# A change to a kernel

A Trainium2 kernel in raw Bass. Each change is traced through the code before it is run; then its result is given, and at the end why.

## The inputs

From the reference program:

~~~python
D_MODEL = 1024
BATCH = 1
SEQ = 1024
DEPTH = 1
DEC_BATCH = 8
DEC_SEQ = 8
PAST_LEN = 1024
PAGE_SIZE = 128
HEAD_DIM = 64
MIX_WIDTH = D_MODEL
N_HEADS = MIX_WIDTH // HEAD_DIM
H_A = N_HEADS // 2
R_A = 4
G_A = H_A // R_A
H_B = N_HEADS - H_A
ROT_DIM = HEAD_DIM // 4
ROPE_THETA = 500000.0
CMP_STRIDE = 16
CMP_LEN = 2 * CMP_STRIDE
CMP_HID = 2 * HEAD_DIM
SLC_BLK = 64
SLC_TOP = 16
N_LOCAL = 2
FORCE_BONUS = 1.0e4
WIN_A = 512
DIL_PAIRS = ((128, 1), (512, 4), (2048, 16))
DIL_MAX = 2048
Q_BLK = 128
WIN_PAD = -(-WIN_A // Q_BLK) * Q_BLK
CONV_W = 3
D_FF = ((8 * D_MODEL // 3 + 255) // 256) * 256
EPS = 1e-6
TINY = 1e-30
SCALE = HEAD_DIM ** -0.5
SPLITS = (H_A * HEAD_DIM, 2 * G_A * HEAD_DIM, 2 * G_A * HEAD_DIM, 2 * G_A * HEAD_DIM, 3 * H_A, H_B * HEAD_DIM, 2 * H_B * HEAD_DIM)
IN_DIM = sum(SPLITS)
kernel_name = 'hybrid_nsa_dilated_convglu_step'
~~~

The reference program's inputs, by name, type and shape:

~~~text
x_prompt: float32 [1, 1024, 1024]
x_sample: float32 [8, 8, 1024]
cache_cmp: float32 [80, 128, 2, 2, 64]
cache_slc: float32 [80, 128, 2, 2, 64]
state_win: float32 [8, 512, 2, 2, 64]
state_dil: float32 [8, 1024, 2, 8, 64]
state_conv: float32 [8, 2, 2816]
page_table: int32 [8, 8]
g_attn: float32 [1024]
w_in: float32 [1024, 2840]
gq_a: float32 [64]
gk_cmp: float32 [64]
gk_slc: float32 [64]
gk_win: float32 [64]
gq_b: float32 [64]
gk_b: float32 [64]
pe_cmp_k: float32 [32, 64]
w1_cmp_k: float32 [2048, 128]
w2_cmp_k: float32 [128, 64]
pe_cmp_v: float32 [32, 64]
w1_cmp_v: float32 [2048, 128]
w2_cmp_v: float32 [128, 64]
w_o: float32 [1024, 1024]
g_ffn: float32 [1024]
w_gate: float32 [1024, 2816]
w_up: float32 [1024, 2816]
conv_w: float32 [3, 2816]
conv_b: float32 [2816]
w_down: float32 [2816, 1024]
~~~

## The kernel

This version passes the check below. Parts that the changes do not touch are left out, as marked.

~~~python
from contextlib import ExitStack
import numpy as np
import concourse.bass as bass
from concourse import mybir
F32 = mybir.dt.float32
F32R = mybir.dt.float32r
I32 = mybir.dt.int32
U32 = mybir.dt.uint32
ALU = mybir.AluOpType
ACT = mybir.ActivationFunctionType
AX = mybir.AxisListType.X
P = 128
D = 1024
SEQ = 1024
DB = 8
DT = 8
PAST = 1024
NS = DB * DT
E = 64
HA = 8
HB = 8
GA = 2
RA = HA // GA
ROT = 16
# ... lines 25 to 28 left out
PAGES = PAST // PAGE
# ... lines 30 to 33 left out
NCMP = PAST // CMP_STRIDE - 1
KC = D // P
TILES = SEQ // P
# ... lines 37 to 42 left out
        self.eng, self.sem, self.n, self.i, self.per = eng, sem, 0, None, 0
# ... lines 44 to 49 left out
    def enter(self, i, per, first=0):
# ... lines 51 to 75 left out
    src = t["state_win"][:, DT:WIN].rearrange("b s c g e -> b (s c g e)").rearrange("b (p n) -> b p n", p=rows // 8)
# ... lines 77 to 80 left out
def project(nc, t, o, scratch, const, pages):
    with ExitStack() as ctx:
        sb = lambda name, shape, dt=F32: ctx.enter_context(nc.sbuf_tensor(name, shape, dt))
        ps = lambda name, shape: ctx.enter_context(nc.psum_tensor(name, shape, F32))
        sem = lambda name: ctx.enter_context(nc.semaphore(name))
        ident = const.ident
# ... lines 87 to 140 left out
        def loop_tiles(eng, body, chain=None, per=0):
# ... lines 142 to 313 left out
        def _(dve):
# ... lines 315 to 345 left out
            for G, (name, c0, wd, heads, grow) in enumerate(GROUPS):
                def tile(i, k, G=G, heads=heads, wd=wd, grow=grow):
# ... lines 348 to 362 left out
                    if G + 1 < NG and k == 1:
# ... lines 364 to 366 left out
                        nc.vector.tensor_tensor(w_lo[(G + 1) % 2][:, cs, 0:w], raw[:, cs, 0:w], w_hi[(G + 1) % 2][:, cs, 0:w].bitcast(F32),
                                                ALU.subtract).then_inc(w_lo_done, 1)
                    if heads is not None:
# ... lines 370 to 375 left out
                        if grow[1] - grow[0] == 1 and a == 2:
                            for b in range(2):
                                ins = nc.vector.tensor_tensor(zv[:, b], zv[:, b], gv[:, 0].to_broadcast([r, h, E]), ALU.mult)
# ... lines 379 to 388 left out
                        for b in range(a):
# ... lines 390 to 394 left out
                            ins = nc.vector.tensor_tensor(vb[:, :, 8:16], v[:, :, 0:8], bc(ct[:, 24:32], 8), ALU.mult)
# ... lines 396 to 398 left out
                        for b, (v, va, vb) in enumerate(n_ops):
                            ins = nc.vector.tensor_tensor(v[:, :, 0:ROT], va, vb, ALU.add)
                            if b == a - 1:
                                ins.then_inc(z_done, 1)
                loop_tiles(dve, tile, chain, per=8 if heads is not None else 0)
def dil_bias(delta):
    mult = sum(((delta >= 0) & (delta <= w) & (delta % d == 0)).astype(np.float64) for w, d in ((128, 1), (512, 4), (2048, 16)))
    return np.where(mult > 0, -np.log(np.maximum(mult, 1.0)), BIG).astype(np.float32)
NBLK = PAST // SLC_BLK
# ... lines 408 to 416 left out
S_BLK = S_ZERO + NS
# ... lines 418 to 429 left out
def tables():
# ... lines 431 to 452 left out
    blocks = np.tile(np.arange(NBLK)[None, :], (P, 1))
# ... lines 454 to 459 left out
    sample = np.concatenate([s_dil, n_dil[:, NS - DT:], s_win, n_causal[:, NS - DT:], s_zero, blocks, overlap, same, n_dil, n_causal], 1)
# ... lines 461 to 464 left out
    sb = lambda name, shape: ctx.enter_context(nc.sbuf_tensor(name, shape, F32))
    k = Bag()
    k.ident = sb("k_ident", [P, P])
# ... lines 468 to 472 left out
    sb = lambda name, shape: ctx.enter_context(nc.sbuf_tensor(name, shape, F32, side="right"))
# ... lines 474 to 486 left out
        sb = lambda name, shape, dt: ctx.enter_context(nc.sbuf_tensor(name, shape, dt, side="right"))
        self.first = sb("k_first", [P, 2 * PAGES * 2 * P], F32)
# ... lines 489 to 501 left out
        src = t["cache_cmp"].rearrange("b (l p) c g e -> (b l) (p c g e)", l=LANES)
        n = 2 * m + i
        nc.gpsimd.indirect_dma_start(self.rows(m, i), None, src, bass.IndirectOffsetOnAxis(self.index[:, n:n + 1], 0)).then_inc(self.rows_in[m % 2], 16)
class Held:
    def __init__(self, nc, ctx):
        self.kv = ctx.enter_context(nc.sbuf_tensor("a_kv_nat", [P, 2, TILES, 2, E], F32, side="right"))
# ... lines 508 to 510 left out
def attention_buffers(nc, ctx, held):
    sb = lambda name, shape, dt=F32: ctx.enter_context(nc.sbuf_tensor(name, shape, dt))
    sem = lambda name: ctx.enter_context(nc.semaphore(name))
# ... lines 514 to 525 left out
    b.kv_nat = held.kv
# ... lines 527 to 530 left out
    b.kv_in = [sem(f"a_kv_in{k}") for k in range(2)]
# ... lines 532 to 534 left out
class Loader:
    def __init__(self, sp, t, o, scratch, b):
        self.sp, self.t, self.b = sp, t, b
# ... lines 538 to 542 left out
        src = (self.qb if p < HB else self.qa)[:, :, p % 8 * E:(p % 8 + 1) * E]
        self.sp.dma_start(self.b.q_nat[:, p % 2], src).then_inc(self.b.q_in[p % 2], 16)
    def kv(self, m):
        for c in range(2):
# ... lines 547 to 551 left out
            self.sp.dma_start(self.b.kv_nat[:, m % 2, :, c, :], src).then_inc(self.b.kv_in[m % 2], 16)
# ... lines 553 to 561 left out
def prepare(nc, t, o, scratch, const, b, pages):
    ident, w1, w2, peT = const.ident, const.w1, const.w2, const.peT
# ... lines 564 to 566 left out
    with ExitStack() as ctx:
        sb = lambda name, shape, dt=F32: ctx.enter_context(nc.sbuf_tensor(name, shape, dt))
        sem = lambda name: ctx.enter_context(nc.semaphore(name))
# ... lines 570 to 579 left out
        turned = [ctx.enter_context(nc.psum_tensor(f"c_turned{k}", [P, 512], F32)) for k in range(TURNS)]
        hidden = [[ctx.enter_context(nc.psum_tensor(f"c_hidden{k}{g}", [P, 512], F32)) for g in range(GA)] for k in range(2)]
        prompt_out = turned[TURNS - 1]
        hid_at = lambda m, c, g: hidden[m % 2][g][:, c * 256:c * 256 + parts(m) * NS].rearrange("p (b n) -> p b n", n=NS)[:, :, 0:NCMP]
        small = ctx.enter_context(nc.psum_tensor("c_small", [P, 512], F32))
# ... lines 585 to 589 left out
        pe_done, pe_copied, hid_done, hid_read, tanh_in, tanh_done, gelu_done, kv_done, kv_read, kv_out, gates_up, zeroed, vchain = (
# ... lines 591 to 593 left out
        def parts(m):
# ... lines 595 to 633 left out
        def _(pool):
            nc.gpsimd.memset(b.bd_dil[:], 0.0).then_inc(zeroed, 1)
            nc.gpsimd.memset(b.bd_nsa[:], 0.0).then_inc(zeroed, 1)
            pool.wait_ge(t_filled, new + 2)
            nc.gpsimd.memset(kv, 0.0).then_inc(zeroed, 1)
# ... lines 639 to 761 left out
        def _(dve):
# ... lines 763 to 765 left out
            for x in range(2):
                ins = copy(bias_rows[0:1, :, x, :], hidden[0][x][0:1, :].rearrange("p (c n) -> p c n", c=2)[:, :, 0:P])
            ins.then_inc(bias_copied, 1)
            for n in range(0, len(chunks_of(0)), 2):
                take(dve, copy, 0, n)
            dve.wait_ge(zeroed, 2)
            dve.wait_ge(t_filled, new + 1)
            bank = new % TURNS
            for g in range(2):
                hp = slice(g * E, (g + 1) * E)
                for a in range(4):
                    ins = copy(b.bd_dil[hp, :, a, g * DT:(g + 1) * DT], turned[bank][hp, a * NS:(a + 1) * NS].rearrange("p (b t) -> p b t", t=DT))
            ins.then_inc(t_evac[bank], 1)
            dve.wait_ge(t_filled, new + 2)
            bank = (new + 1) % TURNS
            for g in range(2):
                hp = slice(g * E, (g + 1) * E)
                for r in range(RA):
                    ins = copy(b.bd_nsa[hp, :, (g * RA + r) * DT:(g * RA + r + 1) * DT], turned[bank][hp, r * NS:(r + 1) * NS].rearrange("p (b t) -> p b t", t=DT))
            ins.then_inc(t_evac[bank], 1)
# ... lines 786 to 795 left out
            def kv_out_of(m):
                dve.wait_ge(kv_done, m + 1)
                copy(b.kc_T[:, 2 * m:2 * m + 2, 0:NCMP], small[:, 0:P].rearrange("p (b n) -> p b n", n=NS)[:, :, 0:NCMP])
                ins = copy(b.vc[0:NCMP, 2 * m:2 * m + 2, :], small[0:NCMP, P:3 * P].rearrange("p (b n) -> p b n", n=P))
                if m == PROMPT:
                    dve.wait_ge(zeroed, 3)
                    ins = copy(kv[0:NCMP].rearrange("p c g e -> p (c g e)"), prompt_out[0:NCMP, 0:4 * E])
                ins.then_inc(kv_read, 1)
            for m in range(JOBS):
# ... lines 805 to 808 left out
                for c in range(2):
                    for g in range(GA):
                        ins = nc.vector.tensor_scalar(h[:, c, nb * g:nb * (g + 1), 0:NCMP], hid_at(m, c, g), pe_bias[:, c:c + 1], None, ALU.add)
                ins.then_inc(hid_read, 1)
# ... lines 813 to 818 left out
                nc.vector.tensor_tensor(y, y, x, ALU.mult).then_inc(tanh_in, 1)
# ... lines 820 to 824 left out
                nc.vector.tensor_tensor(y, y, x, ALU.mult).then_inc(gelu_done, 1)
            kv_out_of(JOBS - 1)
ORDER_D = [("d", 7), ("d", 6), ("d", 1), ("d", 0), ("sd", 0), ("d", 5), ("d", 4), ("d", 3), ("d", 2)]
ORDER_N = [("l", 7), ("l", 6), ("c", 0), ("w", 7), ("w", 6), ("sc", 0), ("l", 1), ("l", 0), ("w", 1), ("w", 0), ("l", 5), ("l", 4), ("w", 5), ("w", 4),
           ("sl", 0), ("l", 3), ("l", 2), ("w", 3), ("w", 2), ("sw", 0)]
ND, NN = len(ORDER_D), len(ORDER_N)
PASSES = HB + HA
UNITS = [(k, p, j) for p in range(PASSES) for k, j in (ORDER_D if p < HB else ORDER_N)]
NU = len(UNITS)
UNIT = {u: n for n, u in enumerate(UNITS)}
LAG_T, LAG_V = 3, 4
# ... lines 836 to 846 left out
def slot_of(m):
    return m % 2 if m < HB else {8: 2, 9: 0, 10: 1, 11: 3}[m]
# ... lines 849 to 892 left out
def prompt_chunks(u):
    kind, p, j = UNITS[u]
    if kind == "c":
        return 2
    a, z = key_blocks(kind, j)
    return -(-(z - a) // 4)
def chunk_plan(turn):
    chunk, parts = {}, {}
    def add(*key):
        chunk[key] = len(chunk)
    for s in range(-1, STAGES):
        if 0 <= s < NU and UNITS[s][0] == "sl":
            add("new", s)
        u = s - LAG_T
        if 0 <= u < NU:
            kind = UNITS[u][0]
# ... lines 909 to 915 stand in the diff
        for e in turn[s]:
            add(*e)
        u = s - LAG_V
        if 0 <= u < NU and UNITS[u][0] in ("sd", "sc", "sl", "sw"):
            add("pv", u)
    return chunk, parts
def by_act(e):
    if e[0] == "Q" and e[1] > HB:
        return True
# ... lines 925 to 930 stand in the diff
        taken[eng][key] = len(taken[eng]) + 1
    for s in range(-1, STAGES):
        kind = lambda lag: UNITS[s - lag][0] if 0 <= s - lag < NU else ""
        if kind(0) == "sl":
            add("v", "new", s)
        u = s - LAG_T
# ... lines 937 to 943 stand in the diff
            add("a" if kind(LAG_V) == "sd" else "v", "pv", s - LAG_V)
    return {key: (eng, n) for eng in "av" for key, n in taken[eng].items()}
def score_banks():
    def width(u):
        kind, p, j = UNITS[u]
        if kind in "dlw":
# ... lines 950 to 953 left out
    for u in range(NU):
        n = -(-width(u) // 512)
        first = min(range(3 - n + 1), key=lambda x: (max(used[x:x + n]), x))
# ... lines 957 to 961 left out
    for u, (kind, p, j) in enumerate(UNITS):
        if kind in "dlw" and j % 2 == 0:
# ... lines 964 to 967 left out
RING = 4
# ... lines 969 to 973 left out
WIDTH = {"sd": SDW, "sc": NCMP, "sl": PAST + NS, "sw": SWW}
def attend(nc, t, o, scratch, const, b, past_out, held):
    ident, masks, smask = const.ident, const.masks, const.smask
    turn_at, split_at = work_plan()
    CH, PART = chunk_plan(turn_at)
    OUT = emptying_plan(turn_at)
    AT = {c: key for key, c in CH.items()}
    JOB, TOTAL = pv_jobs()
# ... lines 982 to 1001 stand in the diff
        pS = sb("l_pS", [P, PS_ALL])
        so = sb("l_so", [P, P])
        nmin = sb("l_nmin", [P, E_SLOTS])
        nmin2 = sb("l_nmin2", [NS, 1])
        total = sb("l_total", [P, E_SLOTS])
        rtot = sb("l_rtot", [P, E_SLOTS])
        c_min = sb("l_c_min", [P, TILES])
        c_sum = sb("l_c_sum", [P, TILES])
# ... lines 1010 to 1019 left out
        S_AT, S_PRIOR = score_banks()
        s_ps = lambda u: s_all[:, S_AT[u] * 512:min(S_AT[u] * 512 + 1024, 3 * 512)]
        t_ps = [ctx.enter_context(nc.psum_tensor(f"l_t{k}", [P, 512], F32)) for k in range(RING)]
        o_ps = ctx.enter_context(nc.psum_tensor("l_o", [P, 512], F32))
        s_filled, masked, exped, rt_ready, normed = (sem("l_" + x) for x in ("s_filled", "masked", "exped", "rt_ready", "normed"))
# ... lines 1025 to 1031 stand in the diff
        acc_out = [sem(f"l_acc_out{k}") for k in range(2)]
        win_out, oT_out = sem("l_win_out"), sem("l_oT_out")
        block = ctx.enter_context(nc.Block())
        waited = {}
        def need(eng, event, value):
            if waited.get((id(eng), id(event)), 0) < value:
                waited[id(eng), id(event)] = value
                eng.wait_ge(event, value)
        def filled(eng, *key):
            need(eng, t_filled, CH[key] + 1)
# ... lines 1042 to 1051 left out
        def last_job(m):
            if m < HB:
                return JOB["d", m, 2]
            return JOB["l" if m % 2 == 0 else "w", HB + RA * ((m - HB) // 2) + RA - 1, 2]
        last_score = lambda m: UNIT["d", m, 2] if m < HB else UNIT["l" if m % 2 == 0 else "w", HB + RA * ((m - HB) // 2) + RA - 1, 2]
        BEFORE = {m: max([x for x in range(m) if slot_of(x) == slot_of(m)], default=None) for m in range(12)}
# ... lines 1058 to 1063 left out
        sample = lambda u: UNITS[u][0][0] == "s"
# ... lines 1065 to 1068 left out
        def _(sp):
# ... lines 1070 to 1088 left out
            for s in stages():
                p, at = pass_at(s)
                for j, cols in ((4, slice(0, SEQ // 2)), (2, slice(SEQ // 2, SEQ))):
                    if s == UNIT["d", HB - 1, j] + 1:
                        done(sp, masked, s - 1)
                        sp.dma_start(masks[:, cols], t["masks"][:, M_SLC + cols.start:M_SLC + cols.stop]).then_inc(mask_in, 16)
                for kind, n in split_at[s - 1] if s >= 0 else ():
                    if kind == "Q" and n + 2 < PASSES:
                        sp.wait_ge(q_lo, n + 1)
# ... lines 1098 to 1104 stand in the diff
                        filled(sp, *e)
                        if e[1] + 1 < HB:
                            ld.kd(e[1] + 1, 0)
                        else:
                            load_k(0)
                    if e[0] == "ksw" and e[2] == 2 and e[1] + 1 < PASSES:
                        filled(sp, *e)
                        load_k(e[1] + 1 - HB)
                u = unit_at(s, LAG_V)
                if u is not None and sample(u):
                    kind, q, _ = UNITS[u]
                    if kind == "sd" and q + 1 < HB:
                        filled(sp, "pv", u)
                        ld.kd(q + 1, 1)
                    if kind == "sl" and q + 1 < PASSES:
                        filled(sp, "pv", u)
                        load_v(q + 1 - HB)
                    if kind == "sw" and q + 1 < PASSES:
# ... lines 1123 to 1129 stand in the diff
                if s == base(HB):
                    load_v(0)
                    load_wv(0)
                if p > 0 and at == LAG_V + 1:
# ... lines 1134 to 1138 left out
            emptied(sp, ("pv", UNIT["sw", PASSES - 1, 0]))
            sp.dma_start(scratch["oT"], oT_s[:]).then_inc(oT_out, 16)
            for k in range(2):
                sp.wait_ge(acc_out[k], 16 * (PASSES // 2))
            sp.wait_ge(oT_out, 16)
            sp.wait_ge(win_out, 16)
# ... lines 1145 to 1153 stand in the diff
                    nc.gpsimd.tensor_tensor(q_split[:, :, E:2 * E], b.q_nat[:, n % 2], q_split[:, :, 0:E].bitcast(F32), ALU.subtract).then_inc(q_lo, 1)
                elif kind == "K":
# ... lines 1156 to 1164 stand in the diff
                    nc.gpsimd.tensor_tensor(vc_split[:, n, E:2 * E], b.kvc_nat[:, n, 1, :], vc_split[:, n, 0:E].bitcast(F32), ALU.subtract).then_inc(c_lo, 1)
            def norm(u):
                kind, p, j = UNITS[u]
                k = u % E_SLOTS
                done(pool, rt_ready, u)
                if kind == "c":
                    e = e_ring[:, k, 0:TILES * NS].rearrange("p (a n) -> p a n", n=NS)
                    nc.gpsimd.tensor_tensor(e, e, c_sum[:].unsqueeze(2).to_broadcast([P, TILES, NS]), ALU.mult).then_inc(normed, 1)
                    return
                if sample(u):
                    r, w = ROWS[kind], WIDTH[kind]
                    e, rt = e_ring[0:r, k, 0:w], rtot[0:r, k:k + 1]
                    if kind == "sd":
                        nc.gpsimd.tensor_scalar(e, e, rt, 1.0, ALU.mult, ALU.mult).then_inc(normed, 1)
                    elif kind == "sc":
                        ch.step(nc.gpsimd.tensor_scalar(e_ring[0:r, k, NS:NS + w], e, rt, b.gate_s[:, sample_of(p), 0:1], ALU.mult, ALU.mult))
                        nc.gpsimd.tensor_scalar(e, e, rt, 1.0, ALU.mult, ALU.mult).then_inc(normed, 1)
                    else:
                        g = 1 if kind == "sl" else 2
                        nc.gpsimd.tensor_scalar(e, e, rt, b.gate_s[:, sample_of(p), g:g + 1], ALU.mult, ALU.mult).then_inc(normed, 1)
# ... lines 1185 to 1188 left out
                nc.gpsimd.tensor_scalar(e, e, rtot[:, k:k + 1], g, ALU.mult, ALU.mult).then_inc(normed, 1)
            for s in stages():
# ... lines 1191 to 1195 left out
                if u is not None and UNITS[u][0] == "c":
                    done(pool, masked, u)
                    e = e_ring[:, u % E_SLOTS, 0:TILES * NS].rearrange("p (a n) -> p a n", n=NS)
                    nc.gpsimd.tensor_tensor(e, e, c_min[:].unsqueeze(2).to_broadcast([P, TILES, NS]), ALU.subtract).then_inc(c_shifted, 1)
                for kind, n in split_at[s]:
                    split(kind, n)
                if at == 0 and 0 < p < HB:
                    done(pool, masked, UNIT["sd", p - 1, 0])
                    x = S_ND + NS - DT - p * DT
                    nc.gpsimd.tensor_copy(smask[:, KDW:SDW], smask[:, x:x + NS]).then_inc(tails, 1)
                if at == 0 and p > HB:
                    done(pool, masked, UNIT["sw", p - 1, 0])
                    x = S_NC + NS - DT - (p - HB) * DT
# ... lines 1209 to 1216 stand in the diff
                c = CH[key]
                if c >= RING:
                    emptied(pe, AT[c - RING])
                return t_ps[c % RING]
            def qk(u):
                kind, p, j = UNITS[u]
# ... lines 1223 to 1265 left out
            def tr(u):
# ... lines 1267 to 1269 left out
                if kind in "dlw":
                    a, z = key_blocks(kind, j)
                    blocks = list(range(z - 1, a - 1, -1))
# ... lines 1273 to 1297 left out
            def pv(u):
                kind, p, j = UNITS[u]
                i = sample_of(p)
                if kind in "dlw":
                    if j % 2:
                        return
                    n, m = JOB[kind, p, j], load_of(kind, p)
# ... lines 1305 to 1312 stand in the diff
                        if g:
                            need(pe, o_free, g)
                    else:
# ... lines 1316 to 1326 stand in the diff
                    return
                emptied(pe, *(("tr", u, q) for q in range(1 if kind == "sc" else 2)))
                dst = ring("pv", u)
                at = PS_AT[kind]
                def groups(lhs, rhs, first, last):
                    for g in range(GA):
                        ins = nc.tensor.matmul(dst[g * E:(g + 1) * E, 0:RA * DT], lhs[:, g * E:(g + 1) * E], rhs[:, g * RA * DT:(g + 1) * RA * DT],
                                               start=first, stop=last)
# ... lines 1335 to 1416 left out
        def copy_out(eng, copy, e):
# ... lines 1418 to 1437 left out
            else:
                if p == HB:
                    done(eng, s_filled, UNIT["sd", HB - 1, 0])
                else:
                    done(eng, s_filled, UNIT["sl" if e[2] < 2 else "sw", p - 1, 0])
                dst, src = (ks_T[:, e[2] * 512:(e[2] + 1) * 512] if e[2] < 2 else kw_T), src[:]
            copy(dst, src).then_inc(taken[OUT[e][0]], 1)
        def probs_at(u, n):
            kind, p, j = UNITS[u]
# ... lines 1447 to 1452 stand in the diff
            if kind == "sc":
                return [(pS[0:NCMP, at:at + 2 * NS], 2 * NS, NCMP)]
            if kind == "sd":
                if n == 0:
                    return [(pS[:, at:at + 512], 512, P)]
                return [(pS[:, at + 512:at + KD * P + P], 3 * P, P)]
            m = 8 if kind == "sl" else 4
# ... lines 1460 to 1472 left out
        def _(act):
            copy = lambda dst, src: nc.scalar.activation(dst, src, ACT.Copy)
            def split(kind, n):
                if kind == "Q":
                    need(act, b.q_in[n % 2], 16 * (n // 2 + 1))
                    if n > 0:
                        filled(act, "Q", n - 1, 1)
                    copy(q_split[:, :, 0:E], b.q_nat[:, n % 2]).then_inc(q_hi, 1)
                elif kind == "K":
                    need(act, b.kv_in[n % 2], 32 * (n // 2 + 1))
                    if n > 0:
# ... lines 1484 to 1497 stand in the diff
                    copy(vc_split[:, n, 0:E], b.kvc_nat[:, n, 1, :]).then_inc(c_hi, 1)
            def exp(u):
                kind, p, j = UNITS[u]
                k = u % E_SLOTS
                if kind != "c":
                    done(act, masked, u)
                else:
                    need(act, c_shifted, p - HB + 1)
                    e = e_ring[:, k, 0:TILES * NS]
                    nc.scalar.activation(e, e, ACT.Exp, scale=-1.0).then_inc(exped, 1)
                    return
                if sample(u):
                    r, w = ROWS[kind], WIDTH[kind]
                else:
                    a, z = key_blocks(kind, j)
                    r, w = P, (z - a) * P
# ... lines 1514 to 1530 stand in the diff
            for s in stages():
                u = unit_at(s, 1)
                if u is not None:
# ... lines 1534 to 1541 stand in the diff
                        dst, w, r = sample_probs(u, 0)[0]
                        copy(dst, t_ps[CH["tr", u, 0] % RING][0:r, 0:w]).then_inc(taken["a"], 1)
                for e in turn_at[s]:
                    if by_act(e):
                        copy_out(act, copy, e)
                u = unit_at(s, LAG_V)
                if u is not None and UNITS[u][0] == "sd":
# ... lines 1549 to 1551 left out
                    copy(so[:], t_ps[CH["pv", u] % RING][:, 0:P]).then_inc(taken["a"], 1)
# ... lines 1553 to 1556 left out
                if u is not None and UNITS[u][0] in "dw" and UNITS[u][2] % 2 == 0:
# ... lines 1558 to 1561 left out
                    copy(o_low[:], o_ps[E:2 * E, 0:2 * P]).then_inc(o_copied, 1)
        @block.vector
        def _(dve):
# ... lines 1565 to 1568 left out
            def low(u):
# ... lines 1570 to 1587 left out
                elif kind == "sl":
# ... lines 1589 to 1594 left out
                    mask(e_ring[0:r, k, PAST:PAST + NS], t_ps[c % RING][0:r, 0:NS], smask[0:r, x:x + NS], nmin2[:]).then_inc(taken["v"], 1)
# ... lines 1596 to 1606 left out
            def ratio(u):
# ... lines 1608 to 1610 left out
                if kind == "c":
                    e3 = e_ring[:, k, 0:TILES * NS].rearrange("p (a n) -> p a n", n=NS)
                    if p > HB:
                        done(dve, normed, UNIT["c", p - 1, 0])
                    ch.step(nc.vector.reduce_sum(c_sum[:], e3, AX))
                    ch.step(nc.vector.tensor_scalar(c_sum[:], c_sum[:], TINY, None, ALU.max))
                    ch.step(nc.vector.reciprocal(c_sum[:], c_sum[:]))
                    g = b.gate_p[:, :, 3 * (p - HB):3 * (p - HB) + 1].rearrange("p a c -> p (a c)")
                    nc.vector.tensor_tensor(c_sum[:], c_sum[:], g, ALU.mult).then_inc(rt_ready, 1)
                    return
# ... lines 1621 to 1639 stand in the diff
                for n in range(1 if kind == "sc" else 2):
                    if n == 0 and kind in ("sl", "sd"):
                        continue
                    c = CH["tr", u, n]
                    filled(dve, "tr", u, n)
                    if kind == "sd" and n == 1:
                        copy(pS[:, 512:KD * P], t_ps[c % RING][:, 0:2 * P])
                        copy(pS[0:NS, KD * P:KD * P + P], t_ps[c % RING][0:NS, 2 * P:3 * P]).then_inc(taken["v"], 1)
                        continue
                    dst, w, r = sample_probs(u, n)[0]
                    copy(dst, t_ps[c % RING][0:r, 0:w]).then_inc(taken["v"], 1)
            def out_sample(u):
# ... lines 1652 to 1657 left out
                if kind == "sc":
                    ins = copy(oa_s[:], v)
                elif kind == "sl":
                    ins = nc.vector.tensor_tensor(oa_s[:], v, oa_s[:], ALU.add)
                else:
                    ins = nc.vector.tensor_tensor(oT_s[:, 0:4, i * DT:(i + 1) * DT], v.rearrange("p (a c) -> p a c", c=DT),
                                                  oa_s[:].rearrange("p (a c) -> p a c", c=DT), ALU.add)
                ins.then_inc(taken["v"], 1)
            def choose(e):
# ... lines 1667 to 1670 left out
                if kind == "ot":
                    for g in range(2):
                        hp = slice(g * E, (g + 1) * E)
                        ins = copy(oT_s[hp, 4:8, p * DT:(p + 1) * DT], src[hp, 0:P].rearrange("p (a q) -> p a q", q=32)[:, :, g * DT:(g + 1) * DT])
                    ins.then_inc(taken["v"], 1)
                elif kind == "sel1":
                    copy(sel[:, 0, :], src[0:NS, 0:NBLK]).then_inc(taken["v"], 1)
                else:
                    copy(sel[:, 1, :], src[0:NS, 0:NBLK]).then_inc(taken["v"], 1)
                    emptied(dve, e)
                    free = slice(1, NBLK - 1)
                    blk = smask[0:NS, S_BLK:S_BLK + NBLK]
# ... lines 1683 to 1687 left out
            for s in stages():
                u = unit_at(s, 0)
                if u is not None:
                    low(u)
                u = unit_at(s, 1)
                if u is not None:
                    ratio(u)
                u = unit_at(s, LAG_T)
# ... lines 1696 to 1703 stand in the diff
                    elif not by_act(e):
                        copy_out(dve, copy, e)
                u = unit_at(s, LAG_V)
                if u is not None and UNITS[u][0] in ("sc", "sl", "sw"):
                    out_sample(u)
                u = unit_at(s, LAG_V + 1)
                if u is not None and UNITS[u][0] in "dw" and UNITS[u][2] % 2 == 0:
# ... lines 1711 to 1715 left out
                    nc.vector.tensor_tensor(acc[p % 2 * E:(p % 2 + 1) * E, j * P:(j + 2) * P], o_ps[0:E, 0:2 * P], o_low[:], ALU.add).then_inc(o_free, 1)
CHUNKS = DFF // P
PAIRS = CHUNKS // 2
CONV_W = 3
HALF = D // 2
# ... lines 1721 to 1724 left out
def finish(nc, t, o, scratch, past_out, held):
    with ExitStack() as ctx:
        sem = lambda name: ctx.enter_context(nc.semaphore(name))
        ps = lambda name, shape: ctx.enter_context(nc.psum_tensor(name, shape, F32))
        sb = lambda name, shape, dt=F32: ctx.enter_context(nc.sbuf_tensor(name, shape, dt))
        ident = sb("f_ident", [P, P])
# ... lines 1731 to 1750 left out
        sb = lambda name, shape, dt=F32: ctx.enter_context(nc.sbuf_tensor(name, shape, dt))
# ... lines 1752 to 1769 left out
        py = [ps(f"o_py{k}", [P, D]) for k in range(3)]
# ... lines 1771 to 1783 left out
        (taps_in, state_in, state_turned, past_done, wd_in, gu_hi_done, gu_lo_done, wd_hi_done, wd_lo_done, filled, copied,
         convolved, silu_done, g_made, g_hi_done, g_lo_done, d_filled, d_added, vchain, zeroed, kept_turned, kept_rows, y_out,
         s_filled, s_copied, passed) = (
            sem("m_" + n) for n in ("taps_in state_in state_turned past_done wd_in gu_hi_done gu_lo_done wd_hi_done wd_lo_done filled "
# ... lines 1788 to 1802 left out
        DOWN = [*range(0, 8), 16, 17, *range(8, 16)]
# ... lines 1804 to 1814 left out
        def _(sp):
# ... lines 1816 to 1820 left out
            sp.dma_start(ident[:], t["ident"]).then_inc(const_in, 16)
# ... lines 1822 to 1880 left out
        def _(pool):
            nc.gpsimd.memset(epst[:], EPS).then_inc(eps_set, 1)
            pool.wait_ge(y_filled, STEPS)
            nc.gpsimd.memset(ext[:, 0:CONV_W - 1], 0.0).then_inc(zeroed, 1)
        @block.tensor
        def _(pe):
            o_products = ((o_hi, w_hi), (o_hi, w_lo), (o_lo, w_hi))
            def product(n, c, half, j, first, final):
                r = tile_rows(n)
                a, w = o_products[j]
                hs = slice(half * HALF, (half + 1) * HALF)
# ... lines 1892 to 1928 left out
            def part(i, q):
# ... lines 1930 to 1940 left out
                last.then_inc(filled, 1)
# ... lines 1942 to 1951 left out
            def turn_s(i, k):
# ... lines 1953 to 1956 left out
                last.then_inc(filled, 1)
            def down(i, units):
                for d in units:
                    tile, half = DOWN[d] // 2, DOWN[d] % 2
                    r = P if tile < TILES else NS
                    tok, hs = slice(tile * P, tile * P + r), slice(half * HALF, (half + 1) * HALF)
# ... lines 1963 to 2001 left out
        def _(act):
# ... lines 2003 to 2051 left out
            act.wait_ge(zeroed, 1)
            act.wait_ge(past_done, 1)
            def body(i, first, last):
                for q in range(NP):
# ... lines 2056 to 2062 left out
                    act.wait_ge(filled, i * NP + (q + 1))
                    nc.scalar.activation(c, a, ACT.Identity, bias=taps[:, 2 * i + k, 3:4], scale=taps[:, 2 * i + k, 2:3])
                    if q % 3 < 2:
                        ins = nc.scalar.activation(ext[:, CONV_W - 1 + t0:CONV_W - 1 + t0 + w], a, ACT.Copy)
                    else:
                        nc.scalar.activation(ext_s[:, :, 0:CONV_W - 1], past[:, chunk_in(i, k), :].rearrange("p a (b w) -> p (a b) w", w=CONV_W - 1), ACT.Copy)
                        ins = nc.scalar.activation(ext_s[:, :, CONV_W - 1:], a.rearrange("p (b s) -> p b s", s=DT), ACT.Copy)
                    ins.then_inc(copied, 1)
# ... lines 2071 to 2095 left out
        def _(dve):
            def split_o(n):
                r = tile_rows(n)
                dve.wait_ge(o_hi_done, n + 1)
                nc.vector.tensor_tensor(o_lo[:, n % 2, :, 0:r], rows[:, n % 2, :, 0:r], o_hi[:, n % 2, :, 0:r].bitcast(F32), ALU.subtract).then_inc(o_lo_done, 1)
            def split_h(n):
                r, tok = tile_rows(n), tokens(n)
                dve.wait_ge(h_hi_done, n + 1)
                nc.vector.tensor_tensor(h_lo[:, :, tok], chunks(ph[:])[:, :, 0:r], h_hi[:, :, tok].bitcast(F32), ALU.subtract).then_inc(h_lo_done, 1)
            def add_x(n):
# ... lines 2106 to 2108 left out
                nc.vector.tensor_tensor(x[0:r, n, :], py[n % 3][0:r, :], x[0:r, n, :], ALU.add).then_inc(y_added, 1)
# ... lines 2110 to 2112 left out
                nc.vector.scalar_tensor_tensor(out=hn[0:r, n % 2, :], in0=x[0:r, n, :], scalar=rroot[0:r, k], in1=gain[0:r, :],
                                               op0=ALU.mult, op1=ALU.mult).then_inc(h_ready, 1)
            def split_gu(i, k, m):
                dve.wait_ge(gu_hi_done, i * 4 + 2 * k + {GATE: 1, UP: 2}[m])
                nc.vector.tensor_tensor(gu_lo[k][:, m], raw_gu[:, m], gu_hi[k][:, m].bitcast(F32), ALU.subtract).then_inc(gu_lo_done, 1)
            for c in range(KC):
# ... lines 2119 to 2122 left out
                nc.vector.tensor_tensor(w_lo[:, c, :], w_raw[c], w_hi[:, c, :].bitcast(F32), ALU.subtract).then_inc(w_lo_done, 1)
# ... lines 2124 to 2141 left out
            def split_g(i, q):
                k, (t0, w) = q // 3, PARTS[q % 3]
                dve.wait_ge(g_hi_done, i * NP + (q + 1))
                nc.vector.tensor_tensor(g_lo[:, k, t0:t0 + w], gated[q % 2][:, 0:w], g_hi[:, k, t0:t0 + w].bitcast(F32), ALU.subtract).then_inc(g_lo_done, 1)
            def add(i, units):
                for d in units:
                    tile, half = DOWN[d] // 2, DOWN[d] % 2
                    r = P if tile < TILES else NS
                    xs = x[0:r, tile, half * HALF:(half + 1) * HALF]
                    dve.wait_ge(d_filled, i * UNITS_D + (d + 1))
                    nc.vector.tensor_tensor(xs, pd[d % 3][0:r, :], xs, ALU.add).then_inc(d_added, 1)
            def body(i, first, last):
                for q in range(NP):
# ... lines 2155 to 2163 left out
                    nc.vector.scalar_tensor_tensor(out=cv, in0=taps_at[1], scalar=taps[:, 2 * i + k, 1:2], in1=cv, op0=ALU.mult, op1=ALU.add).then_inc(vchain, 1)
                    dve.wait_ge(vchain, i * NP + (q + 1))
                    nc.vector.scalar_tensor_tensor(out=cv, in0=taps_at[0], scalar=taps[:, 2 * i + k, 0:1], in1=cv, op0=ALU.mult, op1=ALU.add).then_inc(convolved, 1)
# ... lines 2167 to 2169 left out
                    nc.vector.tensor_tensor(gated[q % 2][:, 0:w], c, u, ALU.mult).then_inc(g_made, 1)
# ... lines 2171 to 2182 left out
                    if q == (3 if last else 4):
                        dve.wait_ge(wd_hi_done, i + 1)
                        nc.vector.tensor_tensor(wd_lo[:], raw_d, wd_hi[:].bitcast(F32), ALU.subtract).then_inc(wd_lo_done, 1)
# ... lines 2186 to 2199 left out
def rope_table():
    half = ROT // 2
# ... lines 2202 to 2228 left out
                b.kd_v = early.enter_context(nc.sbuf_tensor("a_kd_v", [P, KD, 512], F32))
# ... lines 2230 to 2232 left out
def kernel(**inputs):
# ... lines 2234 to 2239 left out
    data = {n: x[n] for n in ("x_prompt", "x_sample", "cache_cmp", "cache_slc", "state_win", "state_dil", "state_conv", "page_table",
                              "w_in", "w2_cmp_k", "w2_cmp_v", "w_o", "w_gate", "w_up", "w_down")}
    data.update(
        ident=np.eye(P, dtype=np.float32), lane=(np.arange(P) % (P // PAGES)).astype(np.float32)[:, None],
# ... lines 2244 to 2248 left out
    data = {n: np.ascontiguousarray(a) for n, a in data.items()}
# ... lines 2250 to 2255 left out
~~~

## The check

Each version is built for the chip and then run in the instruction-level simulator with its race detector on. The run must end, and the outputs must be finite and agree with the reference within bounds. A version can fail by a data race, a semaphore race, a deadlock, NaN or inf, wrong values, a read of memory that it has not written, or a refusal by the build. The simulator fills memory that was never written with NaN and refuses most reads of bytes that still belong to an earlier tile.

## Change 1, to the kernel above

~~~diff
--- before.py
+++ after.py
@@ -909,7 +909,8 @@
             if kind in "dlwc":
                 for n in range(prompt_chunks(u)):
                     add("tr", u, n)
-                    parts[u, n] = len(parts)
+                    if kind == "c":
+                        parts[u, n] = len(parts)
             else:
                 for n in range(1 if kind == "sc" else 2):
                     add("tr", u, n)
@@ -925,6 +926,8 @@
     if e[0] == "ksw":
         return e[2] < 2
     return e[0] in ("Q", "K", "kd", "C") and e[-1] % 2 == 1
+def probs_by_act(u, n):
+    return (u + n) % 2 == 0
 def emptying_plan(turn):
     taken = {"a": {}, "v": {}}
     def add(eng, *key):
@@ -937,7 +940,8 @@
         if kind(LAG_T):
             n_all = prompt_chunks(u) if kind(LAG_T) in "dlwc" else 1 if kind(LAG_T) == "sc" else 2
             for n in range(n_all):
-                add("a" if n == 0 and kind(LAG_T) in ("sl", "sd") else "v", "tr", u, n)
+                by = probs_by_act(u, n) if kind(LAG_T) in "dlw" else n == 0 and kind(LAG_T) in ("sl", "sd")
+                add("a" if by else "v", "tr", u, n)
         for e in turn[s]:
             add("a" if by_act(e) else "v", *e)
         if kind(LAG_V) in ("sd", "sc", "sl", "sw"):
@@ -982,20 +986,20 @@
     with ExitStack() as ctx:
         sb = lambda name, shape, dt=F32: ctx.enter_context(nc.sbuf_tensor(name, shape, dt))
         sem = lambda name: ctx.enter_context(nc.semaphore(name))
-        late = sb("l_late", [P, 3 * SEQ], F32R)
+        late = sb("l_late", [P, 2 * SEQ], F32R)
+        late_v = sb("l_late_v", [P, 2, TILES, E])
         ident_r = sb("l_ident_r", [P, P], F32R)
         q_split = sb("l_q_split", [P, TILES, 2 * E], F32R)
         k_split = sb("l_k_split", [P, TILES, 3 * E], F32R)
         c_split = sb("l_c_split", [NS, GA, 3 * E], F32R)
-        v_split = [sb(f"l_v_split{k}", [P, TILES, 2 * E], F32R)[:] for k in range(3)] + [late[:, 2 * SEQ:3 * SEQ].rearrange("p (a n) -> p a n", a=TILES)]
+        v_held = [sb(f"l_v{k}", [P, TILES, E])[:] for k in range(3)] + [late_v[:, 0]]
         kA = [sb(f"l_kA{k}", [P, SEQ], F32R)[:] for k in range(3)] + [late[:, 0:SEQ]]
         kB = [sb(f"l_kB{k}", [P, SEQ], F32R)[:] for k in range(3)] + [late[:, SEQ:2 * SEQ]]
         qT = [sb(f"l_qT{k}", [P, SEQ], F32R) for k in range(2)]
         kc_AB = sb("l_kc_AB", [P, GA, 2, NS], F32R)
         vc_split = sb("l_vc_split", [P, GA, 2 * E], F32R)
         e_ring = sb("l_e", [P, E_SLOTS, E_W])
-        pT_hi = sb("l_pT_hi", [P, 2, TILES, 2 * P], F32R)
-        pT_lo = sb("l_pT_lo", [P, 2, TILES, 2 * P], F32R)
+        pT = sb("l_pT", [P, 2, TILES, 2 * P])
         pc = sb("l_pc", [P, SEQ], F32R)
         acc = sb("l_acc", [P, SEQ])
         o_low = sb("l_o_low", [E, 2 * P])
@@ -1025,7 +1029,7 @@
         t_filled, hi_done, pv_done, o_copied, o_free = (sem("l_" + x) for x in ("t_filled", "hi_done", "pv_done", "o_copied", "o_free"))
         taken = {"a": sem("l_taken_by_act"), "v": sem("l_taken_by_dve")}
         ident_made, zeroed, tails = sem("l_ident_made"), sem("l_zeroed"), sem("l_tails")
-        q_hi, q_lo, k_hi, k_lo, v_hi, v_lo, c_hi, c_lo = (sem("l_" + x) for x in ("q_hi", "q_lo", "k_hi", "k_lo", "v_hi", "v_lo", "c_hi", "c_lo"))
+        q_hi, q_lo, k_hi, k_lo, v_kept, c_hi, c_lo = (sem("l_" + x) for x in ("q_hi", "q_lo", "k_hi", "k_lo", "v_kept", "c_hi", "c_lo"))
         sel_ready, dve_c, pool_c = sem("l_sel_ready"), sem("l_dve_c"), sem("l_pool_c")
         s_min, c_shifted = sem("l_s_min"), sem("l_c_shifted")
         kvc_in, mask_in, ksk_in, ksv_in, kwk_in, kwv_in = (sem("l_" + x) for x in ("kvc_in", "mask_in", "ksk_in", "ksv_in", "kwk_in", "kwv_in"))
@@ -1098,7 +1102,7 @@
                         ld.q(n + 2)
                     if kind == "V" and n + 2 < 12:
                         sp.wait_ge(k_lo, n + 1)
-                        sp.wait_ge(v_lo, n + 1)
+                        sp.wait_ge(v_kept, n + 1)
                         ld.kv(n + 2)
                 for e in turn_at[s]:
                     if e[0] == "kd" and e[2] == KD - 1:
@@ -1123,7 +1127,7 @@
                         filled(sp, "pv", u)
                         load_wv(q + 1 - HB)
                 if s == base(PASSES - 1) + 2:
-                    need(sp, v_lo, 12)
+                    need(sp, v_kept, 12)
                     for c in range(2):
                         for dst, src in w_o_rows(t, c):
                             sp.dma_start(held.w(c)[dst, :], src).then_inc(held.w_in[c], 16)
@@ -1145,9 +1149,8 @@
         @block.gpsimd
         def _(pool):
             ch = Chain(pool, pool_c)
-            for x in (pT_hi, pT_lo):
-                for k in range(2):
-                    nc.gpsimd.tensor_scalar(x[:, k, 0, 0:P], ident[:], 0.0, 0.0, ALU.mult, ALU.mult).then_inc(zeroed, 1)
+            for k in range(2):
+                nc.gpsimd.tensor_scalar(pT[:, k, 0, 0:P], ident[:], 0.0, 0.0, ALU.mult, ALU.mult).then_inc(zeroed, 1)
             def split(kind, n):
                 if kind == "Q":
                     need(pool, q_hi, n + 1)
@@ -1156,9 +1159,12 @@
                     need(pool, k_hi, n + 1)
                     nc.gpsimd.tensor_tensor(k_split[:, :, E:2 * E], b.kv_nat[:, n % 2, :, 0, :], k_split[:, :, 0:E].bitcast(F32), ALU.subtract).then_inc(k_lo, 1)
                 elif kind == "V":
-                    v = v_split[slot_of(n)]
-                    need(pool, v_hi, n + 1)
-                    nc.gpsimd.tensor_tensor(v[:, :, E:2 * E], b.kv_nat[:, n % 2, :, 1, :], v[:, :, 0:E].bitcast(F32), ALU.subtract).then_inc(v_lo, 1)
+                    if BEFORE[n] is not None:
+                        need(pool, pv_done, last_job(BEFORE[n]) + 1)
+                    if n == 11:
+                        filled(pool, "pv", UNIT["sd", HB - 1, 0])
+                    need(pool, b.kv_in[n % 2], 32 * (n // 2 + 1))
+                    nc.gpsimd.tensor_copy(v_held[slot_of(n)], b.kv_nat[:, n % 2, :, 1, :]).then_inc(v_kept, 1)
                 else:
                     need(pool, c_hi, n + 1)
                     nc.gpsimd.tensor_tensor(c_split[:, n, E:2 * E], b.kvc_nat[0:NS, n, 0, :], c_split[:, n, 0:E].bitcast(F32), ALU.subtract)
@@ -1209,8 +1215,7 @@
                     nc.gpsimd.tensor_copy(smask[:, S_SW + WIN:S_SW + SWW], smask[:, x:x + NS]).then_inc(tails, 1)
                 if s == base(HB) + LAG_V:
                     need(pool, pv_done, JOB["d", HB - 1, 2] + 1)
-                    for x in (pT_hi, pT_lo):
-                        nc.gpsimd.tensor_scalar(x[:, 1, 5, P:2 * P], ident[:], 0.0, 0.0, ALU.mult, ALU.mult).then_inc(zeroed, 1)
+                    nc.gpsimd.tensor_scalar(pT[:, 1, 5, P:2 * P], ident[:], 0.0, 0.0, ALU.mult, ALU.mult).then_inc(zeroed, 1)
         @block.tensor
         def _(pe):
             def ring(*key):
@@ -1305,8 +1310,8 @@
                     blocks = pair_blocks(kind, j)
                     emptied(pe, *(("tr", UNIT[kind, p, x], q) for x in (j + 1, j) for q in range(prompt_chunks(UNIT[kind, p, x]))))
                     if j == 6:
-                        need(pe, v_lo, m + 1)
-                        need(pe, zeroed, 6 if kind == "w" else 4)
+                        need(pe, v_kept, m + 1)
+                        need(pe, zeroed, 3 if kind == "w" else 2)
                     first = kind != "w"
                     if first:
                         g = TOTAL[p, j]
@@ -1316,11 +1321,11 @@
                         c = UNIT["c", p, 0]
                         emptied(pe, ("tr", c, 0), ("tr", c, 1))
                         nc.tensor.matmul(o_ps[:, 0:2 * P], vc_split[:, (p - HB) // RA, :], pc[:, j * P:(j + 2) * P], start=False, stop=False)
-                    v = v_split[slot_of(m)]
+                    v = v_held[slot_of(m)]
                     for x, blk in enumerate(blocks):
-                        for y, probs in enumerate((pT_hi, pT_lo)):
-                            last = nc.tensor.matmul(o_ps[:, 0:2 * P], v[:, blk, :], probs[:, n % 2, x, :],
-                                                    start=(first and x == 0 and y == 0), stop=(kind != "l" and x == len(blocks) - 1 and y == 1))
+                        half = slice(x % 2 * E, (x % 2 + 1) * E)
+                        last = nc.tensor.matmul(o_ps[half, 0:2 * P], v[:, blk, :], pT[:, n % 2, x, :],
+                                                start=(first and x < 2), stop=(kind != "l" and x >= len(blocks) - 2))
                     last.then_inc(pv_done, 1)
                     return
                 if kind == "c":
@@ -1447,6 +1452,13 @@
             a, z = key_blocks(kind, j)
             x = 0 if j % 2 else 1
             return JOB[kind, p, j - j % 2] % 2, x + 4 * n, min(4, z - a - 4 * n), j % 2
+        def take_probs(eng, copy, u, by):
+            for n in range(prompt_chunks(u)):
+                if probs_by_act(u, n) == (by == 0):
+                    k, x, m, half = probs_at(u, n)
+                    filled(eng, "tr", u, n)
+                    copy(pT[:, k, x:x + m, half * P:(half + 1) * P],
+                         t_ps[CH["tr", u, n] % RING][:, 0:m * P].rearrange("p (a n) -> p a n", n=P)).then_inc(taken["v" if by else "a"], 1)
         def sample_probs(u, n):
             kind = UNITS[u][0]
             at = PS_AT[kind]
@@ -1484,14 +1496,7 @@
                         filled(act, "K", n - 1, 3)
                     copy(k_split[:, :, 0:E], b.kv_nat[:, n % 2, :, 0, :])
                     copy(k_split[:, :, 2 * E:3 * E], b.kv_nat[:, n % 2, :, 0, :]).then_inc(k_hi, 1)
-                elif kind == "V":
-                    if BEFORE[n] is not None:
-                        need(act, pv_done, last_job(BEFORE[n]) + 1)
-                    if n == 11:
-                        filled(act, "pv", UNIT["sd", HB - 1, 0])
-                    need(act, b.kv_in[n % 2], 32 * (n // 2 + 1))
-                    copy(v_split[slot_of(n)][:, :, 0:E], b.kv_nat[:, n % 2, :, 1, :]).then_inc(v_hi, 1)
-                else:
+                elif kind == "C":
                     need(act, kvc_in, 16 * 2 * GA)
                     copy(c_split[:, n, 0:E], b.kvc_nat[0:NS, n, 0, :])
                     copy(c_split[:, n, 2 * E:3 * E], b.kvc_nat[0:NS, n, 0, :])
@@ -1514,17 +1519,12 @@
                 e = e_ring[0:r, k, 0:w]
                 nc.scalar.activation(e, e, ACT.Exp, bias=nmin[0:r, k:k + 1], scale=-1.0, accum_out=total[0:r, k:k + 1]).then_inc(exped, 1)
             def take_high(u):
-                kind, p, j = UNITS[u]
+                p = UNITS[u][1]
                 for n in range(prompt_chunks(u)):
-                    src = t_ps[CH["tr", u, n] % RING]
                     filled(act, "tr", u, n)
-                    if kind == "c":
-                        if n == 0 and p > HB:
-                            need(act, pv_done, JOB["w", p - 1, 2] + 1)
-                        copy(pc[0:NS, n * 512:(n + 1) * 512], src[0:NS, :]).then_inc(hi_done, 1)
-                        continue
-                    k, x, m, half = probs_at(u, n)
-                    copy(pT_hi[:, k, x:x + m, half * P:(half + 1) * P], src[:, 0:m * P].rearrange("p (a n) -> p a n", n=P)).then_inc(hi_done, 1)
+                    if n == 0 and p > HB:
+                        need(act, pv_done, JOB["w", p - 1, 2] + 1)
+                    copy(pc[0:NS, n * 512:(n + 1) * 512], t_ps[CH["tr", u, n] % RING][0:NS, :]).then_inc(hi_done, 1)
             copy(ident_r[:], ident[:]).then_inc(ident_made, 1)
             for kind, n in split_at[-1]:
                 split(kind, n)
@@ -1534,8 +1534,10 @@
                     exp(u)
                 u = unit_at(s, LAG_T)
                 if u is not None:
-                    if not sample(u):
+                    if UNITS[u][0] == "c":
                         take_high(u)
+                    elif not sample(u):
+                        take_probs(act, copy, u, 0)
                     elif UNITS[u][0] in ("sl", "sd"):
                         sample_before(act, u)
                         filled(act, "tr", u, 0)
@@ -1621,19 +1623,10 @@
                 r = ROWS[kind] if sample(u) else P
                 nc.vector.reciprocal(rtot[0:r, k:k + 1], total[0:r, k:k + 1]).then_inc(rt_ready, 1)
             def take_low(u):
-                kind, p, j = UNITS[u]
                 for n in range(prompt_chunks(u)):
-                    c = CH["tr", u, n]
-                    src = t_ps[c % RING]
                     need(dve, hi_done, PART[u, n] + 1)
-                    if kind == "c":
-                        ins = nc.vector.tensor_tensor(pc[NS:P, n * 512:(n + 1) * 512], src[0:NS, :], pc[0:NS, n * 512:(n + 1) * 512].bitcast(F32), ALU.subtract)
-                    else:
-                        k, x, m, half = probs_at(u, n)
-                        hs = slice(half * P, (half + 1) * P)
-                        ins = nc.vector.tensor_tensor(pT_lo[:, k, x:x + m, hs], src[:, 0:m * P].rearrange("p (a n) -> p a n", n=P),
-                                                      pT_hi[:, k, x:x + m, hs].bitcast(F32), ALU.subtract)
-                    ins.then_inc(taken["v"], 1)
+                    nc.vector.tensor_tensor(pc[NS:P, n * 512:(n + 1) * 512], t_ps[CH["tr", u, n] % RING][0:NS, :],
+                                            pc[0:NS, n * 512:(n + 1) * 512].bitcast(F32), ALU.subtract).then_inc(taken["v"], 1)
             def take_sample(u):
                 kind, p, j = UNITS[u]
                 sample_before(dve, u)
@@ -1696,8 +1689,10 @@
                 if u is not None:
                     if sample(u):
                         take_sample(u)
+                    elif UNITS[u][0] == "c":
+                        take_low(u)
                     else:
-                        take_low(u)
+                        take_probs(dve, copy, u, 1)
                 for e in turn_at[s]:
                     if e[0] in ("ot", "sel1", "sel2"):
                         choose(e)
~~~

### Trace

1. The diff, hunk by hunk.
- `chunk_plan`: `parts` now numbers only "c" chunks.
- `probs_by_act`: new, `(u + n) % 2 == 0`.
- `emptying_plan`: d/l/w chunks go to "a" or "v" by that parity.
- Buffers: `late` shrinks to `[P, 2*SEQ]`; `late_v` is new; `v_split` F32R becomes `v_held` F32 `[P, TILES, E]`; `pT_hi` and `pT_lo` become one F32 `pT`.
- Semaphores: `v_hi`, `v_lo` become `v_kept`; SP waits follow.
- Pool: two zeroings, then one; V is one copy with waits moved from Act.
- PE pv: `zeroed` waits 2 and 3; one fp32 matmul per block into alternating halves of `o_ps`.
- Act and DVE: `take_probs` added; `take_high`, `take_low` serve only "c".

2. Space and the aliased area. `late` was 3*1024*4 = 12288 bytes; now it is 8192, and `late_v` is 2*8*64*4 = 4096, so 12288 again. The sd copy `pS[:, 512:KD * P]` takes `2 * P` columns, so KD = 6, and `a_kd_v` `[P, KD, 512]` is also 12288 bytes. The wait for the last "sd" pv before slot 3 is filled suggests that the two areas coincide. Does `late_v` break that? `v_held[3]` is `late_v[:, 0]`, written only for n = 11 (`slot_of` gives 3), after `filled(pool, "pv", UNIT["sd", HB - 1, 0])`; the unused second half keeps later tensors at 12288. All other sizes fall. No space problem.

3. The V copy on Pool. For n = 0, 1: `need(pool, b.kv_in[n % 2], 32)`, two DMAs of 16 each. For n = 2: value 64, and SP issues that load only after `k_lo` ≥ 1 and `v_kept` ≥ 1, so no later increment can meet an earlier wait. For a reused slot, `pv_done` of `last_job(BEFORE[n])` protects PE's reads. PE waits `v_kept, m + 1` at j == 6, the first job of each kind in both orders (7, 6 come first). Source and destination are both `[128, 8, 64]` F32 in SBUF, legal for Pool.
Can Pool now deadlock on `pv_done`? Before, Pool waited on `v_hi`, which Act gave after exactly these waits. The new dependency is a subset of the old one.

4. Reuse of `kv_nat` by the w_o load: `need(sp, v_kept, 12)`. It must also cover the K reads of n = 11. Pool's K subtraction waits `k_hi` 12, which follows Act's reads. If K precedes V in `split_at`, Pool's V completing on all cores implies K done, as each Q7 core is FIFO. The plan itself is left out; the SP lines that wait for both `k_lo` and `v_kept` at "V" agree with that order, and the old version used the same Pool position for `v_lo`.

5. Emptying counts. In stage s the plan lists "new", then tr chunks, then turn entries, then pv. Act runs exp, LAG_T, turn, sd pv; DVE runs low, ratio, LAG_T, turn, out. `"sd" in "dlw"` and `"sl" in "dlw"` are false as substrings, so samples keep their old rule, and "c" goes to "v". In `take_probs`, Act (`by = 0`) takes chunks where the parity is True, DVE the others: u = 0, n = 0 Act, n = 1 DVE; u = 1, n = 0 DVE, n = 1 Act. Increments go to "a" and "v" accordingly. Counts match.
`hi_done` now gets increments only in `take_high`, one per "c" chunk in unit order; `PART` numbers the same ones. A "c" unit has two chunks; the first pass waits 1 and 2, the last 15 and 16. Consistent.

6. Overwriting `pT`. `take_probs` has no `pv_done` wait. Does a copy overrun pv two jobs back? In ORDER_D, job (7,6) is units 0, 1, pv at stage 1+4 = 5. The next job on that k is (5,4), unit 5, whose transposes run at stage 8. In ORDER_N, l(7,6) has pv at stage 5, and l(1,0) starts at unit 6, tr at stage 9. The tr chunk's `filled` therefore follows that pv on PE, and the Trainium skill's TensorE page states that matmuls complete in program order. This covers both engines, since each waits for its own chunk.

7. Lost DVE waits. Formerly DVE waited for every chunk of u; now a one-chunk even u leaves DVE unwaited. Could `low` overwrite an `e_ring` slot that PE still transposes? The start of `low` and E_SLOTS are left out. The removed wait helped low(u) only if tr(u − E_SLOTS) fell in an earlier stage, i.e. E_SLOTS ≥ 4. There, low(u) needs the scores of qk(u), which PE produces at stage u, after tr(u − 4) of stage u − 1, if `stages()` runs the same on PE. The scores' completion then orders it. The concern closes on that basis.

8. Zero blocks. `probs_at` gives x = 0 for odd j in half 1 and x = 1 for even j in half 0; so only x = 0, half 0 is unwritten: zeroed for both k, `zeroed` ≥ 2. For "w" j = 6: the odd unit fills 0..4, the even one 1..5, leaving slot 5, half 1. There are 8*4 = 32 "d" jobs, so l jobs are k = 0 and w jobs k = 1; the single `pT[:, 1, 5, P:2 * P]` zeroing suffices, after the last d pv, and `zeroed` reaches 3. "w" j = 0 and 2 have 2 and 4 blocks, fully covered.

9. The matmuls. lhsT is `[128, 64]` F32, rhs `[128, 256]` F32, output 64 × 256 in one bank at partition 0 or 64; both operands are F32, so no mixture. Does `start` on x = 1 clear half 0's bits? The Trainium skill's PSUM page limits the clear to the bank × written quadrants: x = 0 clears quadrants 0, 1 and x = 1 clears 2, 3. Block counts are j + 2 or 6, all even and at least 2, so each half is started, and the last two blocks end each half. For "w", `first` is False, and the "c" matmul adds over both halves after "l" has opened them. `last.then_inc(pv_done, 1)` sits on the final matmul, and completion is in order.
The sum `o_ps[0:E] + o_low` adds even blocks, odd blocks and both parts of the compressed term: each block is counted once. The value is at least as precise as the hi/lo form.

10. Banks and ring. PE reuses a `t_ps` bank only after `emptied(pe, AT[c - RING])`, which takes the engine from OUT; sample chunks already mixed engines there. Each d/l/w chunk now has one reader, where Act and DVE formerly shared a bank in turn. pv waits for all chunks of both units, so both engines' `pT` writes are seen. Every changed dependency is the same or weaker, so no cycle arises.

11. Weighing. No fault found. The riskiest access is the unwaited overwrite of `pT` by two engines, closed by `filled(eng, "tr", u, n)` and PE order. What remains is in hidden lines: the opening of `low`, and any hidden use of a removed name. The forecast is a pass.

Verdict before the run: it passes the check (chance of passing: 86 in 100).

### Result

The version passed the check. It also gave the right result on a Trainium2 chip.

## Why change 1 passed

A near version read memory that it had not written, or went out of bounds:

~~~text
RuntimeError: Attempt to read data for sbuf tensor a_kd_v (id: 53) accessed memory that's potentially conflicting with
  - l_ident_r (line 987, 
~~~

From that version to this one:

~~~diff
--- before.py
+++ after.py
@@ -988,9 +988,10 @@
         sem = lambda name: ctx.enter_context(nc.semaphore(name))
         late = sb("l_late", [P, 2 * SEQ], F32R)
+        late_v = sb("l_late_v", [P, 2, TILES, E])
         ident_r = sb("l_ident_r", [P, P], F32R)
         q_split = sb("l_q_split", [P, TILES, 2 * E], F32R)
         k_split = sb("l_k_split", [P, TILES, 3 * E], F32R)
         c_split = sb("l_c_split", [NS, GA, 3 * E], F32R)
-        v_held = [sb(f"l_v{k}", [P, TILES, E]) for k in range(4)]
+        v_held = [sb(f"l_v{k}", [P, TILES, E])[:] for k in range(3)] + [late_v[:, 0]]
         kA = [sb(f"l_kA{k}", [P, SEQ], F32R)[:] for k in range(3)] + [late[:, 0:SEQ]]
         kB = [sb(f"l_kB{k}", [P, SEQ], F32R)[:] for k in range(3)] + [late[:, SEQ:2 * SEQ]]
@@ -1161,6 +1162,8 @@
                     if BEFORE[n] is not None:
                         need(pool, pv_done, last_job(BEFORE[n]) + 1)
+                    if n == 11:
+                        filled(pool, "pv", UNIT["sd", HB - 1, 0])
                     need(pool, b.kv_in[n % 2], 32 * (n // 2 + 1))
-                    nc.gpsimd.tensor_copy(v_held[slot_of(n)][:], b.kv_nat[:, n % 2, :, 1, :]).then_inc(v_kept, 1)
+                    nc.gpsimd.tensor_copy(v_held[slot_of(n)], b.kv_nat[:, n % 2, :, 1, :]).then_inc(v_kept, 1)
                 else:
                     need(pool, c_hi, n + 1)
~~~

The fragile place is the shrunk `late`. It was 3 × 1024 × 4 = 12288 bytes per partition and is now 8192. `a_kd_v`, `[P, KD, 512]` with KD = 6, also takes 12288 bytes. Earlier code allocates it, and "sd" passes still read it in `attend`.

The near version had no `late_v`. Its next tensor after the 8192 bytes was `ident_r`, which `copy(ident_r[:], ident[:])` fills early. The message says a read of `a_kd_v` conflicts with `l_ident_r`, so the last 4096 bytes of that area had passed to later tensors. The lines around the allocation of `a_kd_v` are left out; the message supplies the overlap.

Here `late_v = sb("l_late_v", [P, 2, TILES, E])` adds 2 × 8 × 64 × 4 = 4096 bytes right after `late`, so `ident_r` stays at 12288, as before the change. Only `late_v[:, 0]` is used, as value slot 3, and only load 11 writes it. `filled(pool, "pv", UNIT["sd", HB - 1, 0])` holds that write until the last "sd" product has read `a_kd_v`.

The deciding rule is the checker's, seen in the message: a read through one tensor is refused where it conflicts with another tensor over the same bytes. Lying there is not itself the fault, since `late_v` lies there too and the version passes: it is written only after the last such read, while `ident_r` is filled early. The near version's own lines needed no such wait for slot 3, because its four `v_held` tensors were allocated after `ident_r`, `q_split`, `k_split` and `c_split`, so in order of allocation they lie more than 12288 bytes past the start of `late`.

The trace in hindsight. The forecast was right. Step 2 decided it: it summed 12288 against 8192 + 4096, inferred the overlap with `a_kd_v` from the wait for the last "sd" product, and noted that the unused half of `late_v` keeps later tensors in place. The near run confirms that overlap. Step 4 rested in part on the left-out plan order of K before V, and step 7 on the left-out opening of `low`, the value of `E_SLOTS` and `stages()`. The pass closes both for the simulated run; the chip result was also right.

To carry over. When a change shrinks a tensor that stands over a region another live tensor still reads, check that the tensors after it keep their offsets, and that whatever fills the freed part waits for the last of those reads.
